# A change to a kernel

A Trainium2 kernel in raw Bass. Each change is traced through the code before it is run; then its result is given, and at the end why.

## The inputs

From the reference program:

~~~python
D_MODEL = 2048
BATCH = 1
SEQ = 128
DEPTH = 1
DEC_BATCH = 1
DEC_SEQ = 256
PAST_LEN = 128
GRID_W = 64
D_MIX = D_MODEL
GLA_WIDTH = D_MIX // 2
GLA_HEADS = 4
GLA_DV = GLA_WIDTH // GLA_HEADS
GLA_DK = GLA_DV // 2
GLA_KDIM = GLA_HEADS * GLA_DK
GLA_RANK = 16
GLA_TAU = 16.0
GLA_CHUNK = 64
HY_WIDTH = D_MIX - GLA_WIDTH
HY_ORDER = 2
HY_SHORT = 3
HY_BANDS = 16
HY_PE_DIM = 1 + 2 * HY_BANDS
HY_FILTER_HIDDEN = 64
HY_TARGET = 1e-2
HY_FAST_PCT = 0.3
HY_SLOW_PCT = 1.5
N_GROUPS = 4
EXP_PER_GROUP = 4
N_EXPERTS = N_GROUPS * EXP_PER_GROUP
TOP_K_IN_GROUP = 2
D_EXPERT = D_MODEL // 4
N_IN_COLS = 2 * GLA_KDIM + 2 * GLA_WIDTH + 2 * GLA_RANK + (HY_ORDER + 1) * HY_WIDTH
EPS = 1e-6
kernel_name = 'hybrid_gla_hyena_hmoe_diffusion_step'
~~~

The reference program's inputs, by name, type and shape:

~~~text
x_prompt: float32 [1, 128, 2048]
x_sample: float32 [1, 256, 2048]
c: float32 [1, 2048]
state_gla_fwd: float32 [1, 1, 4, 128, 256]
state_gla_bwd: float32 [1, 1, 4, 128, 256]
c_ctx: float32 [2048]
w_ada: float32 [1, 2048, 12288]
b_ada: float32 [1, 12288]
g_pre_mix: float32 [1, 2048]
g_post_mix: float32 [1, 2048]
g_pre_ffn: float32 [1, 2048]
g_post_ffn: float32 [1, 2048]
w_in: float32 [1, 2048, 6176]
w_dec_f: float32 [1, 16, 512]
b_dec_f: float32 [1, 512]
w_dec_b: float32 [1, 16, 512]
b_dec_b: float32 [1, 512]
g_gla: float32 [1, 256]
hy_conv_w: float32 [1, 3, 3072]
hy_conv_b: float32 [1, 3072]
hy_w1: float32 [1, 33, 64]
hy_b1: float32 [1, 64]
hy_w2: float32 [1, 64, 64]
hy_b2: float32 [1, 64]
hy_w3: float32 [1, 64, 4096]
hy_freq: float32 [1, 64]
hy_bias: float32 [1, 2, 1024]
g_hy: float32 [1, 1024]
w_out: float32 [1, 2048, 2048]
w_router_grp: float32 [1, 2048, 4]
b_router_grp: float32 [1, 4]
w_router_exp: float32 [1, 2048, 16]
b_router_exp: float32 [1, 16]
w_exp_gate: float32 [1, 16, 2048, 512]
w_exp_up: float32 [1, 16, 2048, 512]
w_exp_down: float32 [1, 16, 512, 2048]
~~~

## The kernel

This version passes the check below. Parts that the changes do not touch are left out, as marked.

~~~python
import math
from contextlib import ExitStack
import numpy as np
import concourse.bass as bass
from concourse import mybir
F32 = mybir.dt.float32
I32 = mybir.dt.int32
ALU = mybir.AluOpType
ACT = mybir.ActivationFunctionType
AX = mybir.AxisListType
P = 128
D = 2048
KT = D // P
SEQ, DEC = 128, 256
NT = (SEQ + DEC) // P
TOK = NT * P
COND = [0, 1, 1]
# ... lines 18 to 22 left out
HALF = HYW // 2
# ... lines 24 to 26 left out
NE = NG * EPG
DE = 512
EPS = 1e-6
NCOL = 512
COL_Q, COL_K, COL_V, COL_G = 0, 512, 1024, 2048
COL_LR, COL_HY = 3072, 3104
SLOT = 4096
RING = 3
BLK = 64
# ... lines 36 to 89 left out
class Engine:
    def __init__(self, eng, step_sem):
        self.e, self.step, self.n, self.last = eng, step_sem, {}, None
    def op(self, ins, sem=None):
        sem = self.step if sem is None else sem
        ins.then_inc(sem, 1)
        self.n[sem.name] = self.n.get(sem.name, 0) + 1
        self.last = (sem, self.n[sem.name])
    def sync(self):
        self.e.wait_ge(*self.last)
ARENA = 26112
MIX = 6144
AT_ARENA = RING * SLOT
AT_HT = AT_ARENA + ARENA
AT_MOD = AT_HT + KT * TOK
AT_GAIN = AT_MOD + 6 * NCOL
MEM = AT_GAIN + 4 * NCOL
MOE_SLOTS = [0, SLOT, 2 * SLOT, 20480, 30720, 12288, 16384, 34816, 38912]
LOADS_A_EXPERT = 6
def build(nc, T):
    ctx = ExitStack()
    with ctx:
        def sb(name, shape, dt=F32):
            return ctx.enter_context(nc.sbuf_tensor("s_" + name, shape, dt))
        sems = {}
        def S(name):
            if name not in sems:
                sems[name] = ctx.enter_context(nc.semaphore(name))
            return sems[name]
        mem = sb("mem", [P, MEM])
        ring_mem = mem[:, 0:AT_ARENA]
        arena = mem[:, AT_ARENA:AT_HT]
        hT = mem[:, AT_HT:AT_MOD].rearrange("p (k t) -> p k t", k=KT)
        mod = mem[:, AT_MOD:AT_GAIN].rearrange("p (q n) -> p q n", q=6)
        gain = mem[:, AT_GAIN:MEM].rearrange("p (q n) -> p q n", q=4)
        base = sb("base", [P, 4 * P + 32])
        masks = sb("masks", [P, 2, P], I32)
        ones = sb("ones", [P, P])
        reset = sb("reset", [P, TOK])
        attm = sb("attm", [P, 2, 2, P])
        sT = sb("sT", [P, KT, 32])
        modT = sb("modT", [P, 2, 2, KT])
        colA = sb("colA", [P, 50])
        colB = sb("colB", [P, 96])
# ... lines 134 to 139 stand in the diff
        tab_i = sb("tab_i", [P, MAXB + 2 + NE], I32)
        idx_i = sb("idx_i", [BLK, 1], I32)
        ident, tri = base[:, 0:P], base[:, P:2 * P]
        sel = base[:, 2 * P:4 * P].rearrange("p (c m) -> p c m", c=2)
        total = base[:, 4 * P:4 * P + 32]
        ps = ctx.enter_context(nc.psum_tensor("ps", [P, 8, NCOL], F32))
        def region(start, *shape, rows=P):
            n = int(np.prod(shape))
            assert start + n <= ARENA, (start, n)
            v = arena[0:rows, start:start + n]
# ... lines 150 to 152 left out
            sizes = dict(zip(names, shape))
            return v.rearrange(f"p ({' '.join(names)}) -> p {' '.join(names)}", **sizes)
        x_sb = region(2 * MIX, NT, D)
        y_sb = region(3 * MIX, NT, D)
        h_tm = region(0, NT, D)
        w1s = region(24576, HID, rows=PE_DIM)
        w2s = region(24640, HID, rows=HID)
        pe_sb = region(24704, TOK, rows=PE_DIM)
        ftmp = region(25088, 2, TOK, rows=HID)
# ... lines 162 to 221 left out
        y_dram = nc.dram_tensor("y_slots", [NE * BLK + 3 * DEC, D], F32).ap()
        gate_dram = nc.dram_tensor("gate_rows", [2, D], F32).ap()
        tok_dram = nc.dram_tensor("tok_of_slot", [(MAXB + 1) * BLK, 1], I32).ap()
        x_rows = [T["x_prompt"][0], T["x_sample"][0, 0:P], T["x_sample"][0, P:2 * P]]
        out_rows = [T["y_prompt"][0], T["y_sample"][0, 0:P], T["y_sample"][0, P:2 * P]]
        uses, used = {}, {b: [] for b in range(8)}
        def nth_read(reader, key):
            names = used[uses[key][0]]
            return sum(reader in uses[k][1] for k in names[:uses[key][2]])
        def wait_read(eng, reader, key):
            eng.wait_ge(S(f"free_{reader}{uses[key][0]}"), nth_read(reader, key))
        def take(pe, bank, key, readers=("dve",)):
            assert key not in uses, key
            if used[bank]:
                for r in uses[used[bank][-1]][1]:
                    wait_read(pe, r, used[bank][-1])
            uses[key] = (bank, readers, len(used[bank]) + 1)
            used[bank].append(key)
        def filled(key):
            return S(f"full{uses[key][0]}")
        def read(eng, key):
            bank, _, nth = uses[key]
            eng.wait_ge(S(f"full{bank}"), nth)
            return bank
# ... lines 246 to 258 stand in the diff
                ins.then_inc(S("ring_used"), 1)
                released.append((S("ring_used"), n))
            else:
                ins.then_inc(filled(key), 1)
                released.append((filled(key), uses[key][2]))
        def w_block(w, row0, col0):
            return w[row0:row0 + 8 * P, col0:col0 + NCOL].rearrange("(k p) n -> p k n", p=P)
        w_ada, w_in, w_out = T["w_ada"][0], T["w_in"][0], T["w_out"][0]
        SCAN = [[(0, None, 0), (1, 0, 1), (2, 2, 3), (3, 3, 4), (4, 4, 5)],
                [(1, None, 0), (0, 0, 1), (5, 2, 3), (4, 3, 4), (3, 4, 5)]]
# ... lines 269 to 276 stand in the diff
        def _(pe):
            mm, tr = nc.tensor.matmul, nc.tensor.transpose
            pe.wait_ge(S("in_base"), 16)
            pe.wait_ge(S("in_rowsA"), 16 * 6)
            take(pe, 5, "colA")
            tr(ps[:, 5, 0:50], rowsA, ident[0:50, 0:50]).then_inc(filled("colA"), 1)
            pe.wait_ge(S("in_rowsB"), 32)
            take(pe, 4, "colB")
            tr(ps[:, 4, 0:96], rowsB, ident[0:96, 0:96]).then_inc(filled("colB"), 1)
# ... lines 286 to 291 stand in the diff
                ada_at[0] += 1
                w = next_slot(pe, w_ada[k * P:(k + 1) * P, third * SLOT:(third + 1) * SLOT])
                for n in range(8):
                    bank, j = ADA_BANK + n // 4, n % 4
                    key = ADA_KEYS[third * 2 + n // 4]
                    if k == 0 and j == 0:
                        take(pe, bank, key)
                    m = mm(ps[32 * j:32 * j + 32, bank, :], sT[:, k, :], w[:, n, :], start=(k == 0),
                           stop=(k == KT - 1), skip_group_check=True)
                    if k == KT - 1 and n == 3:
                        m.then_inc(filled(key), 1)
                slot_done(m, key if k == KT - 1 else None)
            def x_turn(kt):
                take(pe, kt % 2, f"xT{kt}", ("act",))
                for t in range(NT):
                    m = tr(ps[:, kt % 2, t * P:(t + 1) * P], h_tm[:, t, kt * P:(kt + 1) * P], ident)
                m.then_inc(filled(f"xT{kt}"), 1)
            pe.wait_ge(S("sT_ready"), 2)
            for k in range(KT):
                ada_step()
                if k == KT - 8:
                    pe.wait_ge(S("hid_ready"), 1)
                    take(pe, 3, "hid2")
                    mm(ps[0:HID, 3, 0:TOK], w2s, ftmp[:, 1, :], start=True, stop=True).then_inc(filled("hid2"), 1)
                    pe.wait_ge(S("x_scaled"), NT)
                if KT - 8 <= k < KT - 1:
                    for kt in range(3 * (k - KT + 8), min(KT, 3 * (k - KT + 8) + 3)):
                        x_turn(kt)
            def mod_columns(q, bank):
                take(pe, bank, f"modT{q}")
                for m_ in range(4):
                    m = tr(ps[:, bank, m_ * P:(m_ + 1) * P], mod[:, q, m_ * P:(m_ + 1) * P], ident)
                m.then_inc(filled(f"modT{q}"), 1)
            wait_read(pe, "dve", ADA_KEYS[0])
# ... lines 326 to 333 stand in the diff
                    for m_ in range(n):
                        bk = f"{key}_{m_}"
                        if kh == 0:
                            take(pe, banks[m_], bk, readers)
                        for k in range(8):
                            kk = kh * 8 + k
                            if key == "q" and m_ == 0:
                                pe.wait_ge(S("h_modulated"), kk + 1)
                            if kind == "fm":
                                m = mm(ps[:, banks[m_], 0:TOK], v[:, k, m_ * P:(m_ + 1) * P], hT[:, kk, :],
                                       start=(kk == 0), stop=(kk == KT - 1))
                            else:
                                m = mm(ps[:, banks[m_], :], hT[:, kk, m_ * P:(m_ + 1) * P], v[:, k, :],
                                       start=(kk == 0), stop=(kk == KT - 1))
# ... lines 348 to 358 stand in the diff
                j = k % 4
                m = mm(ps[32 * j:32 * j + 32, 4, 0:TOK], wlr[:, k, :], hT[:, k, :], start=(k < 4), stop=(k >= KT - 4),
                       skip_group_check=True)
            m.then_inc(filled("lr"), 1)
            wait_read(pe, "act", "lr")
            pe.wait_ge(S("in_dec"), 128)
            for d in range(2):
                for h in range(HEADS):
# ... lines 367 to 375 stand in the diff
                    take(pe, 4 + t % 2, f"ks{d}{t}", ("act",))
# ... lines 377 to 384 stand in the diff
                for i in range(5):
                    for d in range(2):
                        c = SCAN[d][i][0]
                        r = CHUNK * (c % 2)
                        take(pe, 4 - d, f"upd{h}{i}{d}")
                        m = mm(ps[:, 4 - d, 0:DV], ksT[d][r:r + CHUNK, c // 2, h * DK:(h + 1) * DK],
                               vtm[r:r + CHUNK, c // 2, h * DV:(h + 1) * DV], start=True, stop=True)
                        m.then_inc(filled(f"upd{h}{i}{d}"), 1)
            def gla_scores(h, t):
                take(pe, 5, f"att{h}{t}")
                for d in range(2):
                    m = mm(ps[:, 5, d * P:(d + 1) * P], Bb[d][:, h, t * P:(t + 1) * P],
                           Pb[d][:, h, t * P:(t + 1) * P], start=True, stop=True)
                m.then_inc(filled(f"att{h}{t}"), 1)
            def gla_output(h, t):
                take(pe, t, f"o{h}{t}", ("act", "dve"))
# ... lines 401 to 404 left out
                for d in range(2):
                    mm(ps[:, t, 0:DV], attm[:, t % 2, d, :], vtm[:, t, h * DV:(h + 1) * DV], start=(d == 0),
                       stop=False, skip_group_check=True)
                inter = [(d, c) for d in range(2) for c in (2 * t, 2 * t + 1) if c in STATE_IN[d]]
                for d, c in inter:
                    r = CHUNK * (c % 2)
                    m = mm(ps[r:r + CHUNK, t, 0:DV], Pb[d][:, h, c * CHUNK:(c + 1) * CHUNK],
                           Sst[:, d, STATE_IN[d][c], :], start=False, stop=(d, c) == inter[-1],
                           skip_group_check=True)
                m.then_inc(filled(f"o{h}{t}"), 1)
# ... lines 415 to 421 left out
            def hy_turn(hb, part):
                wait_read(pe, "dve", f"hy{hb}{part}_3")
                for t in range(NT):
# ... lines 425 to 428 left out
                    m.then_inc(filled(key), 1)
            def transform(src, rows, tiles, key, bank, readers):
# ... lines 431 to 434 left out
                m.then_inc(filled(key), 1)
            def filter_taps(ho):
# ... lines 437 to 439 left out
                for t in range(NT):
                    for d in range(2):
                        take(pe, 4 + d, f"f{ho}{t}{d}")
                        mm(ps[:, 4 + d, :], hdn[:, t * P:(t + 1) * P], w3[:, d, :], start=True,
                           stop=True).then_inc(filled(f"f{ho}{t}{d}"), 1)
            def filter_norms(ho):
                pe.wait_ge(S("absf_ready"), NT * (ho + 1))
                for s, q in enumerate(SEQS):
                    take(pe, 4 + s, f"norm{ho}{s}")
                    for t in q["tiles"]:
                        m = mm(ps[:, 4 + s, :], ones[:, :], fs[:, t, :], start=(t == q["tiles"][0]),
                               stop=(t == q["tiles"][-1]))
                    m.then_inc(filled(f"norm{ho}{s}"), 1)
            def filter_spectrum(ho):
# ... lines 454 to 456 left out
                nth = 0
                for q in SEQS:
                    for r in q["re"]:
                        transform(lambda t: fs[:, t, :], r, q["tiles"], f"G{ho}{r}", 4 + nth % 2, ("act",))
                        nth += 1
                    for r in q["im"]:
                        transform(lambda t: ff[:, t, 0, :], r, q["tiles"], f"G{ho}{r}", 4 + nth % 2, ("act",))
                        nth += 1
            def long_conv(ho):
# ... lines 466 to 468 left out
                nth = 0
                for q in SEQS:
                    for re, im in zip(q["re"], q["im"]):
                        for r in (re, im):
# ... lines 473 to 480 stand in the diff
                    for t in q["tiles"]:
                        take(pe, t, f"c{ho}{t}")
                        for r in rows:
# ... lines 484 to 494 stand in the diff
                else:
                    filter_spectrum(ho)
# ... lines 497 to 503 stand in the diff
                    take(pe, kt % 4, f"yT{g}{kt}", ("act",))
                    for t in range(NT):
                        src = gtm[:, t, kt * P:(kt + 1) * P] if g == 0 else \
                            z2[:, t, kt // 4, (kt % 4) * P:(kt % 4 + 1) * P]
                        m = tr(ps[:, kt % 4, t * P:(t + 1) * P], src, ident)
                    m.then_inc(filled(f"yT{g}{kt}"), 1)
# ... lines 510 to 520 stand in the diff
                    key, bank = f"h2T{t}{g}", (0, 1, 2, 4)[g]
                    take(pe, bank, key, ("act" if g % 2 == 0 else "dve",))
                    for i in range(4):
                        kt = 4 * g + i
                        m = tr(ps[:, bank, i * P:(i + 1) * P], h_tm[:, t, kt * P:(kt + 1) * P], ident)
                    m.then_inc(filled(key), 1)
# ... lines 527 to 529 left out
            take(pe, 5, "routerT", ("act",))
            for k in range(KT):
                j = k % 4
                m = mm(ps[32 * j:32 * j + 32, 5, 0:TOK], wr[:, k, :], hT[:, k, :], start=(k < 4), stop=(k >= KT - 4),
                       skip_group_check=True)
            m.then_inc(filled("routerT"), 1)
            def turn_back(t):
                for g in range(4):
                    key, bank = f"h2{t}{g}", (0, 1, 2, 4)[g]
                    take(pe, bank, key, ("act",))
                    for i in range(4):
                        m = tr(ps[:, bank, i * P:(i + 1) * P], hT[:, 4 * g + i, t * P:(t + 1) * P], ident)
                    m.then_inc(filled(key), 1)
# ... lines 543 to 545 left out
            for t in range(NT):
                m = mm(ps[:, 6, t * 32:t * 32 + 32], rT[:, t * P:(t + 1) * P], total, start=True, stop=True,
                       skip_group_check=True)
            m.then_inc(filled("router"), 1)
# ... lines 550 to 560 left out
            m.then_inc(filled("rank"), 1)
# ... lines 562 to 570 left out
            for j in range(LOADS_A_EXPERT):
                pe.sem_inc(S(f"used{j}"), 1)
            pe.sem_inc(S("x_turns"), 1)
# ... lines 574 to 578 left out
            def expert_block(e, b):
                pe.wait_ge(S("he_ready"), b + 1)
                pe.wait_ge(S("x_turned"), b * 2 + 2)
                for kh in range(2):
                    for which in range(2):
                        weights_in(e, 2 * kh + which)
                    for k in range(8):
                        for which in range(2):
# ... lines 587 to 589 left out
                            if k == 7:
                                m.then_inc(S(f"used{2 * kh + which}"), 1)
# ... lines 592 to 602 left out
                for kh in range(2):
# ... lines 604 to 610 left out
                    m.then_inc(S(f"used{4 + kh}"), 1)
# ... lines 612 to 620 left out
            for c in range(2):
                for j in range(4):
                    key = f"gate1{j}{c}"
                    take(pe, 4 * c + j, key)
                    mm(ps[:, 4 * c + j, :], sel[32 * j:32 * j + 2, c, :], mod[32 * j:32 * j + 2, 5, :],
                       start=True, stop=True).then_inc(filled(key), 1)
        @block.sync
        def _(sp):
            sp.dma_start(rowsA[0:16, :], T["c_ctx"].rearrange("(k p) -> k p", p=P)).then_inc(S("in_rowsA"), 16)
            sp.dma_start(rowsA[16:32, :], T["c"][0].rearrange("(k p) -> k p", p=P)).then_inc(S("in_rowsA"), 16)
            sp.dma_start(rowsA[32:40, :], T["g_hy"][0].rearrange("(k p) -> k p", p=P)).then_inc(S("in_rowsA"), 16)
            sp.dma_start(rowsA[40:42, :], T["g_gla"][0].rearrange("(k p) -> k p", p=P)).then_inc(S("in_rowsA"), 16)
# ... lines 633 to 645 stand in the diff
                    w = (wu, wg)[j % 2][e].rearrange("(p k) n -> p k n", k=KT)[:, 8 * (j // 2):8 * (j // 2) + 8, :]
                else:
                    w = wd[e].rearrange("(p k) n -> p k n", k=4)[:, 2 * (j - 4):2 * (j - 4) + 2, :]
# ... lines 649 to 655 stand in the diff
            sp.wait_ge(S("x2_ready"), NT)
            load_weights(0, 4)
            for t in range(NT):
                wait_read(sp, "act", f"h2{t}3")
                sp.dma_start(h_dram[t * P:(t + 1) * P, :], h_tm[:, t, :]).then_inc(S("h_stored"), 16)
            sp.wait_ge(filled("router"), uses["router"][2])
            load_weights(1, 1)
            load_weights(1, 2)
            sp.wait_ge(S("h_stored"), 16 * NT)
            load_weights(0, 5)
            load_weights(1, 0)
            sp.wait_ge(S("tables_ready"), 1)
            for e in range(NE):
                done = sp.value_load(tab_i[0:1, MAXB + 2 + e:MAXB + 3 + e], min_val=1, max_val=MAXB)
                for j in range(LOADS_A_EXPERT):
                    later = LOADS_A_EXPERT * e + j + len(MOE_SLOTS)
                    if later < LOADS_A_EXPERT * NE:
                        sp.wait_ge(S(f"used{j}"), done + 1)
                        sp.nop(nofuse=True)
                        load_weights(*divmod(later, LOADS_A_EXPERT))
            for t in range(NT):
                sp.wait_ge(S("out_ready"), t + 1)
                sp.dma_start(out_rows[t], yga[t][0]).then_inc(S("out_done"), 16)
            sp.wait_ge(S("out_done"), 16 * NT)
        @block.gpsimd
        def _(pool):
            g = Engine(pool, S("pool_step"))
            g.op(nc.gpsimd.memset(sT[:, :, :], 0.0), S("sT_zero"))
            g.op(nc.gpsimd.memset(mod[:, :, :], 0.0), S("rows_zero"))
# ... lines 685 to 690 stand in the diff
            g.op(nc.gpsimd.iota(tok_i[:, :], [[P, NT]], base=0, channel_multiplier=1))
            g.sync()
            g.op(nc.gpsimd.memset(reset[:, :].rearrange("p (c s) -> p c s", s=CHUNK)[:, :, 0:1], 0.0), S("pool_const"))
            pool.wait_ge(S("rows_zero"), 2)
            bias = T["b_ada"][0].rearrange("(q j n) -> j q n", j=4, n=NCOL)
            for c in range(2):
                pool.dma_start(mod[c:P:32, :, :], bias).then_inc(S("in_rows"), 16)
            for i, name in enumerate(("g_pre_mix", "g_post_mix", "g_pre_ffn", "g_post_ffn")):
# ... lines 699 to 701 left out
            pool.dma_start(wlr, w_in[:, COL_LR:COL_LR + 2 * RANK].rearrange("(k p) n -> p k n", p=P)
# ... lines 703 to 710 left out
            for h in range(HEADS):
# ... lines 712 to 719 left out
                for d, name in enumerate(("new_fwd", "new_bwd")):
                    pool.dma_start(T[name][0, 0, h], Sst[:, d, 1, :]).then_inc(S("state_out"), 16)
            for i in range(3):
                rows = slice((NE * BLK) + i * DEC, (NE * BLK) + (i + 1) * DEC)
                pool.dma_start(y_dram[rows, :], T["x_sample"][0]).then_inc(S("y_filled"), 16)
# ... lines 725 to 728 left out
            for hb in range(2):
                for o in range(2):
                    ho = 2 * hb + o
                    cols = slice(hb * HALF, (hb + 1) * HALF)
                    if ho > 0:
                        pool.wait_ge(S("fsd_ready"), NT * ho)
                    if o == 0:
                        pool.dma_start(decay, T["k_decay"][:, :, cols]).then_inc(S("in_decay"), 16)
                    pool.dma_start(w3, w3v[:, :, o, cols]).then_inc(S("in_w3"), 16)
                    pool.dma_start(biasr[0:1, :], T["hy_bias"][0, o:o + 1, cols]).then_inc(S("in_bias"), 16)
            pool.wait_ge(S("mod_ready"), 2)
            for c in range(2):
# ... lines 741 to 746 stand in the diff
            wrg, wre = T["w_router_grp"][0], T["w_router_exp"][0]
            pool.dma_start(wr[:, :, 0:NG], wrg.rearrange("(k p) n -> p k n", p=P)).then_inc(S("in_router"), 16)
# ... lines 749 to 761 stand in the diff
                    pool.indirect_dma_start(
                        out=tok_dram, out_offset=bass.IndirectOffsetOnAxis(ap=slot_i[:, r, t:t + 1], axis=0),
                        in_=tok_i[:, t:t + 1], in_offset=None).then_inc(S("tok_set"), 16)
# ... lines 765 to 785 left out
        def _(act):
            a = Engine(act, S("act_step"))
            A = nc.scalar.activation
            def load(dst, src, sem):
                act.dma_start(dst, src).then_inc(S(sem), 16)
# ... lines 791 to 866 left out
            for hb, part, ho in HYENA_BLOCKS:
# ... lines 868 to 872 left out
                for m_ in range(4):
                    key, c = f"hy{hb}{part}_{m_}", part * 8 + hb * 4 + m_
                    b = read(act, key)
                    a.op(A(hyT[:, m_, :], ps[:, b, 0:TOK], ACT.Identity, bias=colB[:, 72 + c:73 + c],
                           scale=colB[:, 24 + c:25 + c]), freed("act", key))
# ... lines 878 to 948 left out
            act.sem_inc(S("y_read_act"), 1)
            act.sem_inc(S("y_stored"), 1)
            turned(2)
            with act.Fori(0, nblk) as b:
# ... lines 953 to 961 left out
                rows = y_dram[bass.ds(b * BLK, BLK), :].rearrange("r (a c n) -> r a c n", a=2, c=2)
                for c in range(2):
                    act.dma_start(rows[:, :, c, :], ysl[c * BLK:(c + 1) * BLK, :, :]).then_inc(S("y_stored"), 16)
# ... lines 965 to 970 left out
        def _(dve):
# ... lines 972 to 984 left out
            def sine_argument(key, bcol):
# ... lines 986 to 990 left out
                v.op(ve.tensor_scalar(n, u, 1 / (2 * math.pi), MAGIC, ALU.mult, ALU.add))
# ... lines 992 to 994 left out
                v.op(ve.scalar_tensor_tensor(out=u, in0=n, scalar=-TWO_PI_HI, in1=u, op0=ALU.mult, op1=ALU.add))
                v.sync()
                v.op(ve.scalar_tensor_tensor(out=u, in0=n, scalar=-TWO_PI_LO, in1=u, op0=ALU.mult, op1=ALU.add))
# ... lines 998 to 1001 left out
            def mod_row(q):
                b = read(dve, ADA_KEYS[q])
                dve.wait_ge(S("in_rows"), 16 * 10)
                v.op(ve.tensor_tensor(mod[:, q, :], mod[:, q, :], ps[:, b, :], ALU.add), freed("dve", ADA_KEYS[q]))
                if q % 3 == 0:
                    return
                v.sync()
                g = gain[:, {1: 0, 2: 1, 4: 2, 5: 3}[q], :]
                if q % 3 == 1:
                    v.op(ve.scalar_tensor_tensor(out=mod[:, q, :], in0=mod[:, q, :], scalar=1.0, in1=g, op0=ALU.add,
# ... lines 1012 to 1017 stand in the diff
            sine_argument("hid2", 1)
            mod_row(0)
            mod_row(1)
            def mod_columns(q, i):
                b = read(dve, f"modT{q}")
                v.op(ve.tensor_copy(modT[:, i, :, :].rearrange("p c (j m) -> p c j m", j=4),
                                    ps[:, b, :].rearrange("p (m j r) -> p r j m", m=4, j=4)[:, 0:2, :, :]),
                     freed("dve", f"modT{q}"))
            mod_columns(0, 0)
            mod_columns(1, 1)
            v.sync()
            wait_read(dve, "act", f"xT{KT - 1}")
            for kt in range(KT):
                for c, toks in ((0, slice(0, SEQ)), (1, slice(SEQ, TOK))):
# ... lines 1032 to 1037 stand in the diff
                    wait_read(dve, "act", f"la{d}{h}")
                    v.op(ve.tensor_scalar(Pb[d][:, h, :], ps[:, b, 0:TOK], colA[:, 42 + 4 * d + h:43 + 4 * d + h], 0.0,
                                          ALU.add, ALU.min), freed("dve", f"la{d}{h}"))
# ... lines 1041 to 1043 left out
            for d in range(2):
# ... lines 1045 to 1047 left out
                for h in range(HEADS):
                    s = slice(None, None, (1, -1)[d])
                    v.op(ve.tensor_tensor_scan(Bb[d][:, h, s], reset[:, :], Pb[d][:, h, s], 0.0, ALU.mult, ALU.add))
# ... lines 1051 to 1056 stand in the diff
                dve.wait_ge(S("decay_exp"), 3 * (d + 1))
                v.op(ve.tensor_copy(decs[:, d, :, :].rearrange("p h c -> p (h c)"), chunks(Pb[d])[:, :, LAST[d]]))
                v.sync()
                v.op(ve.scalar_tensor_tensor(out=Pb[d], in0=qf, scalar=DK ** -0.5, in1=Pb[d], op0=ALU.mult,
# ... lines 1061 to 1067 stand in the diff
                    if i == 1 and h > 0:
                        dve.wait_ge(S("state_out"), 32 * h)
                    if i == 2:
                        dve.wait_ge(S("in_s0"), 32 * (h + 1))
                    for d in range(2):
# ... lines 1073 to 1075 left out
                        if old is None:
                            v.op(ve.tensor_copy(Sst[:, d, new, :], upd), sem)
                        else:
                            v.op(ve.scalar_tensor_tensor(out=Sst[:, d, new, :], in0=Sst[:, d, old, :],
                                                         scalar=decs[:, d, h, c:c + 1], in1=upd, op0=ALU.mult,
                                                         op1=ALU.add), sem)
# ... lines 1082 to 1148 left out
            def long_conv(ho):
                wait_read(dve, "act", f"G{ho}5")
                for q in SEQS:
                    for re, im in zip(q["re"], q["im"]):
# ... lines 1153 to 1159 left out
                        v.op(ve.tensor_tensor(Yb[:, im, :], Yb[:, im, :], tB, ALU.add), S("Y_ready"))
# ... lines 1161 to 1165 left out
                    b = read(dve, f"c{ho}{t}")
                    dst = zx[:, 0, t, :] if ho % 2 == 0 else z2[:, t, ho // 2, :]
                    v.op(ve.tensor_tensor(dst, ps[:, b, :], zx[:, 1 + ho % 2, t, :], ALU.mult), freed("dve", f"c{ho}{t}"))
# ... lines 1169 to 1174 stand in the diff
                    gla_head(2 * part + 1)
                    if part == 1:
                        inverse_roots(8, NT * HEADS)
                        for t in range(NT):
                            for h in range(HEADS):
                                o, c = gtm[:, t, h * DV:(h + 1) * DV], 8 + t * HEADS + h
# ... lines 1181 to 1195 stand in the diff
                    for i in range(4):
                        kt = 4 * g + i
                        v.op(ve.tensor_scalar(hT[:, kt, t * P:(t + 1) * P], ps[:, b, i * P:(i + 1) * P],
                                              modT[:, 1, COND[t], kt:kt + 1], modT[:, 0, COND[t], kt:kt + 1],
                                              ALU.mult, ALU.add), freed("dve", f"h2T{t}{g}") if i == 3 else None)
            def norm_tile(t):
                wait_read(dve, "act", f"wo3_{t}")
                v.op(ve.tensor_reduce(stat[:, 24 + t:25 + t], stat[:, 36 + 4 * t:40 + 4 * t], AX.X, ALU.add),
                     S("squares_summed"))
                inverse_roots(24 + t, 1)
                if t == 0:
                    dve.wait_ge(S("in_x_again"), 16 * NT)
                v.op(ve.scalar_tensor_tensor(out=x_sb[:, t, :], in0=y_sb[:, t, :], scalar=stat[:, 24 + t:25 + t],
                                             in1=x_sb[:, t, :], op0=ALU.mult, op1=ALU.add), S("x2_ready"))
                if t == 2:
                    h_columns2(0)
# ... lines 1212 to 1219 stand in the diff
                    v.op(ve.tensor_tensor(y_sb[:, t, js], y_sb[:, t, js], ps[:, b, :], ALU.mult), freed("dve", f"wo{nb}_{t}"))
                    if nb == 3:
                        v.sync()
# ... lines 1223 to 1233 left out
            step(ve.tensor_tensor(r_log, lg, br.unsqueeze(1).to_broadcast([P, NT, NG + NE]), ALU.add), freed("dve", "router"))
# ... lines 1235 to 1298 left out
            for name in ("he_ready", "he_turned", "y_read_dve"):
                dve.sem_inc(S(name), 1)
# ... lines 1301 to 1340 left out
def kernel(**inputs):
# ... lines 1342 to 1346 left out
    T = {name: nc.dram_tensor("in_" + name, a.shape, mybir.dt.from_np(a.dtype), kind="ExternalInput").ap()
         for name, a in arrays.items()}
    for name, shape in _OUTS:
        T[name] = nc.dram_tensor("out_" + name, shape, F32, kind="ExternalOutput").ap()
# ... lines 1351 to 1353 left out
~~~

## The check

Each version is built for the chip and then run in the instruction-level simulator with its race detector on. The run must end, and the outputs must be finite and agree with the reference within bounds. A version can fail by a data race, a semaphore race, a deadlock, NaN or inf, wrong values, a read of memory that it has not written, or a refusal by the build. The simulator fills memory that was never written with NaN and refuses most reads of bytes that still belong to an earlier tile.

## Change 1, to the kernel above

~~~diff
--- before.py
+++ after.py
@@ -134,6 +134,7 @@
         hdn = sb("hdn", [HID, TOK])
         stat = sb("stat", [P, 64])
         decs = sb("decs", [P, 2, HEADS, NCH])
+        one_col = sb("one_col", [P, 2, 32])
         slot_i = sb("slot_i", [P, 2, NT], I32)
         wpair = sb("wpair", [P, 2, NT])
         tok_i = sb("tok_i", [P, NT], I32)
@@ -246,13 +247,15 @@
         def freed(reader, key):
             return S(f"free_{reader}{uses[key][0]}")
         loads, released = [], []
-        def slot_view(i):
-            return ring_mem[:, SLOT * (i % RING):SLOT * (i % RING + 1)]
+        def slot_view(slot):
+            return ring_mem[:, SLOT * slot:SLOT * (slot + 1)]
         def next_slot(pe, src):
             i = len(loads)
-            loads.append(src)
-            pe.wait_ge(S(f"ring{i % RING}"), 16 * (i // RING + 1))
-            return slot_view(i).rearrange("p (k n) -> p k n", k=8)
+            slot = i % RING if i < KT else (i - KT + 1) % 2
+            nth = 1 + sum(n == slot for n, _ in loads)
+            loads.append((slot, src))
+            pe.wait_ge(S(f"ring{slot}"), 16 * nth)
+            return slot_view(slot).rearrange("p (k n) -> p k n", k=8)
         def slot_done(ins, key=None):
             if key is None:
                 n = 1 + sum(s is S("ring_used") for s, _ in released)
@@ -269,8 +272,35 @@
         STATE_IN = [{1: 0, 2: 2, 3: 3, 4: 4, 5: 5}, {0: 0, 5: 2, 4: 3, 3: 4, 2: 5}]
         ADA_BANK = 6
         ADA_KEYS = ["ada0", "ada1", "ada2", "ada3", "ada4", "ada5"]
+        CHUNKS, PIECES = 16, 4
+        ADA_SUMS = {("q", 1): 0, ("k", 1): 1, ("v1", 0): 2, ("v1", 1): 3, ("g0", 0): 4, ("g0", 1): 5, ("g1", 0): 6,
+                    ("g1", 1): 7, ("hy00", 0): 8, ("hy00", 1): 9, ("hy01", 1): 10, ("wo0", 1): 11, ("wo1", 0): 12,
+                    ("wo1", 1): 13, ("wo2", 1): 14, ("wo3", 0): 15}
+        PIECES_AFTER = {1: 4, 2: 2, 4: 4, 5: 1, 6: 4, 7: 3, 8: 4, 9: 4, 10: 3, 11: 4, 12: 3, 13: 4, 14: 2, 15: 4,
+                        25: 4, 26: 4, 27: 2, 28: 2, 29: 4, 30: 2}
+        assert sum(PIECES_AFTER.values()) == CHUNKS * PIECES
+        def chunk_place(m):
+            return 2 + m // 4, m // 2 % 2, m % 2
+        def piece_src(n):
+            q, a, b = chunk_place(n // PIECES)
+            rows = n % PIECES * 4 * P
+            cols = q * D + 2 * a * NCOL
+            return w_ada[rows:rows + 4 * P, cols:cols + 2 * NCOL].rearrange("(k p) (j c) -> p k j c", p=P, c=NCOL)[
+                :, :, :, b * 256:(b + 1) * 256]
+        def piece_view(n):
+            at_ = 2 * SLOT + n % 2 * (SLOT // 2)
+            return mem[:, at_:at_ + SLOT // 2].rearrange("p (k n) -> p k n", k=4)
+        SUMS_AT = [AT_MOD if m % 2 == 0 or m in (1, 13) else AT_ARENA + (0 if m < 11 else MIX) for m in range(CHUNKS)]
+        def chunk_sums(m):
+            at_ = SUMS_AT[m]
+            return mem[:, at_:at_ + 2 * NCOL].rearrange("p (c n) -> p c n", c=2)
+        def wait_chunk_summed(eng, m):
+            if m % 4 == 3:
+                bank, _, nth = uses[ADA_KEYS[2 + m // 4]]
+                eng.wait_ge(S(f"full{bank}"), nth)
+            else:
+                eng.wait_ge(S("chunk_summed"), m + 1 - m // 4)
         HYENA_BLOCKS = [(0, 0, None), (0, 1, None), (0, 2, 0), (1, 1, 1), (1, 0, 2), (1, 2, 3)]
-        HYENA_ADA = [(1, 2), (1, 2), (0, 1), (0, 1), (0, 1), (0, 0)]
         TURNED = {c: f"zx{hb}{part}{NT - 1}" for hb, part, c in HYENA_BLOCKS if c is not None}
         block = ctx.enter_context(nc.Block())
         @block.tensor
@@ -286,6 +316,19 @@
             pe.wait_ge(S("in_mlp"), 16 * 6)
             take(pe, 3, "hid1")
             mm(ps[0:HID, 3, 0:TOK], w1s, pe_sb, start=True, stop=True).then_inc(filled("hid1"), 1)
+            def ada_sum(m):
+                q, a, b = chunk_place(m)
+                key, bank = ADA_KEYS[q], ADA_BANK + q % 2
+                if m % 4 == 0:
+                    take(pe, bank, key)
+                pe.wait_ge(S("chunk_ready"), m + 1)
+                for c in range(2):
+                    for j in range(2):
+                        r = 32 * (2 * a + j)
+                        mi = mm(ps[r:r + 32, bank, b * 256:(b + 1) * 256], one_col[:, c, :],
+                                chunk_sums(m)[:, c, j * 256:(j + 1) * 256], start=(c == 0), stop=(c == 1),
+                                skip_group_check=True)
+                mi.then_inc(filled(key) if m % 4 == 3 else S("chunk_summed"), 1)
             ada_at = [0]
             def ada_step():
                 third, k = divmod(ada_at[0], KT)
@@ -326,8 +369,7 @@
             mod_columns(0, 2)
             pe.wait_ge(S("mod_ready"), 1)
             mod_columns(1, 3)
-            def project(key, kind, w, col0, readers=("act",), ada=(0, 0), between=None,
-                        banks=(0, 1, 2, 3)):
+            def project(key, kind, w, col0, readers=("act",), between=None, banks=(0, 1, 2, 3)):
                 n = 4 if kind == "fm" else NT
                 for kh in range(2):
                     v = next_slot(pe, w_block(w, kh * 8 * P, col0))
@@ -348,11 +390,11 @@
                         if kh == 1 and m_ < n - 1:
                             m.then_inc(filled(bk), 1)
                     slot_done(m, bk if kh == 1 else None)
-                    for _ in range(ada[kh]):
-                        ada_step()
+                    if (key, kh) in ADA_SUMS:
+                        ada_sum(ADA_SUMS[key, kh])
                     if kh == 0 and between:
                         between()
-            project("q", "fm", w_in, COL_Q, ada=(1, 2))
+            project("q", "fm", w_in, COL_Q)
             pe.wait_ge(S("in_lr"), 16)
             take(pe, 4, "lr", ("act",))
             for k in range(KT):
@@ -367,9 +409,9 @@
                     take(pe, 4 + h % 2, f"la{d}{h}", ("act", "dve"))
                     mm(ps[:, 4 + h % 2, 0:TOK], wdec[:, d, h * DK:(h + 1) * DK], lrT,
                        start=True, stop=True).then_inc(filled(f"la{d}{h}"), 1)
-            project("k", "fm", w_in, COL_K, ada=(1, 2))
-            project("v0", "tm", w_in, COL_V, ada=(1, 2))
-            project("v1", "tm", w_in, COL_V + NCOL, ada=(1, 2))
+            project("k", "fm", w_in, COL_K)
+            project("v0", "tm", w_in, COL_V)
+            project("v1", "tm", w_in, COL_V + NCOL)
             for d in range(2):
                 pe.wait_ge(S("ks_ready"), d + 1)
                 for t in range(NT):
@@ -377,8 +419,8 @@
                     for h in range(HEADS):
                         m = tr(ps[:, 4 + t % 2, h * DK:(h + 1) * DK], Tb[d][:, h, t * P:(t + 1) * P], ident)
                     m.then_inc(filled(f"ks{d}{t}"), 1)
-            project("g0", "tm", w_in, COL_G, ada=(1, 2))
-            project("g1", "tm", w_in, COL_G + NCOL, ada=(1, 2))
+            project("g0", "tm", w_in, COL_G)
+            project("g1", "tm", w_in, COL_G + NCOL)
             def gla_updates(h):
                 wait_read(pe, "act", "ks12")
                 wait_read(pe, "act", "v1_2")
@@ -473,8 +515,6 @@
                             transform(lambda t: zx[:, 0, t, :], r, q["tiles"], f"Z{ho}{r}", (4, 5, 0, 1, 2, 3)[nth],
                                       ("dve",))
                             nth += 1
-                for _ in range((2, 2, 1, 0)[ho]):
-                    ada_step()
                 for s, q in enumerate(SEQS):
                     rows = q["re"] + q["im"]
                     pe.wait_ge(S("Y_ready"), 6 * ho + (2, 6)[s])
@@ -484,11 +524,11 @@
                             m = mm(ps[:, t, :], dft[:, INV[r, t], :], Yb[:, r, :], start=(r == rows[0]),
                                    stop=(r == rows[-1]))
                         m.then_inc(filled(f"c{ho}{t}"), 1)
-            for (hb, part, ho), ada in zip(HYENA_BLOCKS, HYENA_ADA):
+            for hb, part, ho in HYENA_BLOCKS:
                 if ho is not None:
                     filter_taps(ho)
                 project(f"hy{hb}{part}", "fm", w_in, COL_HY + part * HYW + hb * HALF, readers=("act", "dve"),
-                        ada=ada, between=None if ho is None else (lambda: filter_norms(ho)))
+                        between=None if ho is None else (lambda: filter_norms(ho)))
                 if ho is None:
                     gla_head(2 * part)
                     gla_head(2 * part + 1)
@@ -497,7 +537,6 @@
                 hy_turn(hb, part)
                 if ho is not None:
                     long_conv(ho)
-            assert ada_at[0] == 3 * KT
             for g in range(2):
                 pe.wait_ge(*((S("ygla_ready"), NT * HEADS), (S("yhy_ready"), NT))[g])
                 for kt in range(8):
@@ -510,11 +549,12 @@
             wait_read(pe, "act", "yT17")
             wait_read(pe, "dve", ADA_KEYS[3])
             mod_columns(3, 4)
-            pe.wait_ge(S("mod_ready"), 3)
-            mod_columns(4, 5)
             for nb in range(4):
+                if nb == 3:
+                    pe.wait_ge(S("mod_ready"), 3)
+                    mod_columns(4, 6)
                 project(f"wo{nb}", "tm", w_out, nb * NCOL, readers=("act", "dve"),
-                        banks=(0, 1, 2, 3) if nb % 2 == 0 else (3, 6, 7))
+                        banks=(0, 1, 2, 3) if nb % 2 == 0 else (3, 4, 5))
             for t in range(NT):
                 pe.wait_ge(S("x2_scaled"), t + 1)
                 for g in range(4):
@@ -633,13 +673,27 @@
             sp.dma_start(rowsA[42:46, :], T["b_dec_f"][0].rearrange("(k p) -> k p", p=P)).then_inc(S("in_rowsA"), 16)
             sp.dma_start(rowsA[46:50, :], T["b_dec_b"][0].rearrange("(k p) -> k p", p=P)).then_inc(S("in_rowsA"), 16)
             sp.dma_start(base[:, :], T["k_base"]).then_inc(S("in_base"), 16)
-            for i, src in enumerate(loads):
-                if i >= RING:
-                    sp.wait_ge(*released[i - RING])
-                v = slot_view(i)
+            pieces = [0]
+            def load_piece():
+                n = pieces[0]
+                pieces[0] += 1
+                if n < 2:
+                    sp.wait_ge(*released[max(i for i in range(KT) if loads[i][0] == 2)])
+                else:
+                    sp.wait_ge(S("piece_used"), n - 1)
+                v = piece_view(n).rearrange("p k (j c) -> p k j c", j=2)
+                for j in range(2):
+                    sp.dma_start(v[:, :, j, :], piece_src(n)[:, :, j, :]).then_inc(S(f"piece{n % 2}"), 16)
+            for i, (slot, src) in enumerate(loads):
+                before = [n for n in range(i) if loads[n][0] == slot]
+                if before:
+                    sp.wait_ge(*released[before[-1]])
+                v = slot_view(slot)
                 if len(src.shape) == 3:
                     v = v.rearrange("p (k n) -> p k n", k=8)
-                sp.dma_start(v, src).then_inc(S(f"ring{i % RING}"), 16)
+                sp.dma_start(v, src).then_inc(S(f"ring{slot}"), 16)
+                for _ in range(PIECES_AFTER.get(i - KT, 0)):
+                    load_piece()
             wu, wg, wd = T["w_exp_up"][0], T["w_exp_gate"][0], T["w_exp_down"][0]
             def load_weights(e, j):
                 if j < 4:
@@ -649,7 +703,10 @@
                 i = (LOADS_A_EXPERT * e + j) % len(MOE_SLOTS)
                 sp.dma_start(weights(e, j), w).then_inc(S(f"w{i}"), 16)
             for s in range(RING):
-                sp.wait_ge(*released[max(i for i in range(len(loads)) if i % RING == s)])
+                if s < 2:
+                    sp.wait_ge(*released[max(i for i in range(len(loads)) if loads[i][0] == s)])
+                else:
+                    sp.wait_ge(S("piece_used"), CHUNKS * PIECES)
                 load_weights(0, s)
             wait_read(sp, "dve", "c32")
             load_weights(0, 3)
@@ -685,6 +742,10 @@
             g.op(nc.gpsimd.memset(gain[:, :, :], 0.0), S("rows_zero"))
             g.op(nc.gpsimd.memset(wdec, 0.0), S("wdec_zero"))
             g.op(nc.gpsimd.memset(ones[:, :], 1.0))
+            g.op(nc.gpsimd.memset(one_col[:, :, :], 0.0))
+            g.sync()
+            for c in range(2):
+                g.op(nc.gpsimd.memset(one_col[:, c, c:c + 1], 1.0), S("one_col"))
             g.op(nc.gpsimd.memset(attm[:, :, :, :], 0.0))
             g.op(nc.gpsimd.memset(reset[:, :], 1.0))
             g.op(nc.gpsimd.memset(zero_i, TOK))
@@ -741,6 +802,13 @@
                 pool.dma_start(gate_dram[c].rearrange("(j n) -> j n", j=4), mod[c:P:32, 2, :]
                                ).then_inc(S("gate_rows"), 16)
             wait_read(pool, "dve", "c32")
+            for t in range(NT):
+                pool.dma_start(x_sb[:, t, :], x_rows[t]).then_inc(S("in_x_again"), 16)
+            pool.wait_ge(S("gate_rows"), 32)
+            wait_read(pool, "act", "yT17")
+            for t in range(NT):
+                pool.dma_start(y_sb[:, t, :], gate_dram[COND[t]:COND[t] + 1, :].broadcast_to([P, D])
+                               ).then_inc(S("in_gate"), 16)
             pool.wait_ge(S("mod_ready"), 4)
             g.op(nc.gpsimd.memset(wr, 0.0))
             g.sync()
@@ -749,13 +817,6 @@
             pool.dma_start(wr[:, :, NG:NG + NE], wre.rearrange("(k p) n -> p k n", p=P)).then_inc(S("in_router"), 16)
             pool.dma_start(br[:, 0:NG], T["b_router_grp"].broadcast_to([P, NG])).then_inc(S("in_router"), 16)
             pool.dma_start(br[:, NG:NG + NE], T["b_router_exp"].broadcast_to([P, NE])).then_inc(S("in_router"), 16)
-            for t in range(NT):
-                pool.dma_start(x_sb[:, t, :], x_rows[t]).then_inc(S("in_x_again"), 16)
-            pool.wait_ge(S("gate_rows"), 32)
-            wait_read(pool, "act", "yT17")
-            for t in range(NT):
-                pool.dma_start(y_sb[:, t, :], gate_dram[COND[t]:COND[t] + 1, :].broadcast_to([P, D])
-                               ).then_inc(S("in_gate"), 16)
             pool.wait_ge(S("slots_ready"), 1)
             for r in range(2):
                 for t in range(NT):
@@ -1012,6 +1073,26 @@
                                                  op1=ALU.mult), S("mod_ready"))
                 else:
                     v.op(ve.tensor_tensor(mod[:, q, :], mod[:, q, :], g, ALU.mult), S("mod_ready"))
+            def ada_chunk(m):
+                before = [i for i in range(m) if SUMS_AT[i] == SUMS_AT[m]]
+                if before:
+                    wait_chunk_summed(dve, before[-1])
+                for i in range(PIECES):
+                    n = PIECES * m + i
+                    dve.wait_ge(S(f"piece{n % 2}"), 32 * (n // 2 + 1))
+                    for k in range(4):
+                        for c in range(2):
+                            w, scale, o = piece_view(n)[:, k, :], sT[:, 4 * i + k, c:c + 1], chunk_sums(m)[:, c, :]
+                            if i + k == 0:
+                                v.op(ve.tensor_scalar(o, w, scale, None, ALU.mult))
+                            else:
+                                if c == 0:
+                                    v.sync()
+                                last = (k == 3 and c == 1)
+                                v.op(ve.scalar_tensor_tensor(out=o, in0=w, scalar=scale, in1=o, op0=ALU.mult, op1=ALU.add),
+                                     S("piece_used") if last else None)
+                v.sync()
+                dve.sem_inc(S("chunk_ready"), 1)
             inverse_roots(0, NT)
             for t in range(NT):
                 v.op(ve.tensor_scalar(h_tm[:, t, :], x_sb[:, t, :], stat[:, t:t + 1], None, ALU.mult), S("x_scaled"))
@@ -1032,6 +1113,7 @@
                     v.op(ve.tensor_scalar(hT[:, kt, toks], hT[:, kt, toks], modT[:, 1, c, kt:kt + 1],
                                           modT[:, 0, c, kt:kt + 1], ALU.mult, ALU.add),
                          S("h_modulated") if c == 1 else None)
+            ada_chunk(0)
             for d in range(2):
                 for h in range(HEADS):
                     b = read(dve, f"la{d}{h}")
@@ -1051,6 +1133,7 @@
                 v.sync()
                 last = chunks(Bb[d])[:, :, LAST[d]:LAST[d] + 1].to_broadcast([P, HEADS * NCH, CHUNK])
                 v.op(ve.tensor_tensor(chunks(Tb[d]), last, chunks(Bb[d]), ALU.subtract), S("decay_sums"))
+            ada_chunk(1)
             wait_read(dve, "act", "q_3")
             wait_read(dve, "act", "k_3")
             for d in range(2):
@@ -1061,7 +1144,10 @@
                                              op1=ALU.mult))
                 v.op(ve.tensor_tensor(Bb[d], kf, Bb[d], ALU.mult))
                 v.op(ve.tensor_tensor(Tb[d], kf, Tb[d], ALU.mult), S("ks_ready"))
-            mod_row(2)
+            for m in range(2, 10):
+                ada_chunk(m)
+                if m == 5:
+                    mod_row(2)
             mod_row(3)
             def state_updates(h):
                 for i in range(5):
@@ -1169,6 +1255,8 @@
             for hb, part, ho in HYENA_BLOCKS:
                 if ho is not None:
                     filters(ho)
+                elif part == 1:
+                    ada_chunk(10)
                 short_conv(hb, part)
                 if ho is None:
                     gla_head(2 * part)
@@ -1181,15 +1269,11 @@
                                 v.op(ve.tensor_scalar(o, o, stat[:, c:c + 1], None, ALU.mult), S("ygla_ready"))
                 else:
                     long_conv(ho)
-                if ho == 2:
-                    mod_row(4)
-                    mod_row(5)
             inverse_roots(20, NT)
             for t in range(NT):
                 z = z2[:, t, :, :].rearrange("p a b -> p (a b)")
                 v.op(ve.tensor_scalar(z, z, stat[:, 20 + t:21 + t], None, ALU.mult), S("yhy_ready"))
             mod_columns(3, 0)
-            mod_columns(4, 1)
             def h_columns2(t):
                 for g in (1, 3):
                     b = read(dve, f"h2T{t}{g}")
@@ -1212,8 +1296,19 @@
                 inverse_roots(28 + t, 1)
                 v.op(ve.tensor_scalar(h_tm[:, t, :], x_sb[:, t, :], stat[:, 28 + t:29 + t], None, ALU.mult),
                      S("x2_scaled"))
+            ada_chunk(11)
+            ada_chunk(12)
             dve.wait_ge(S("in_gate"), 16 * NT)
             for nb in range(4):
+                if nb == 1:
+                    mod_row(4)
+                    ada_chunk(13)
+                if nb == 2:
+                    ada_chunk(14)
+                    ada_chunk(15)
+                if nb == 3:
+                    mod_columns(4, 1)
+                    mod_row(5)
                 js = slice(nb * NCOL, (nb + 1) * NCOL)
                 for t in range(NT):
                     b = read(dve, f"wo{nb}_{t}")
~~~

### Trace

1. Hunks in order.
- New SBUF tensor `one_col` [128,2,32].
- `slot_view`/`next_slot`: three slots for loads 0..15, then slots 1,0,1,0…
- Tables `ADA_SUMS`, `PIECES_AFTER`, `SUMS_AT`; helpers for pieces and chunk sums; `HYENA_ADA` removed.
- PE: `ada_sum` into banks 6/7 replaces `ada_step` inside `project` and `long_conv`. modT4 moves to bank 6 before `wo3`; odd `wo` use banks (3,4,5).
- SP: `load_piece` on `piece0/1`; release waits per slot; MoE slot 2 waits `piece_used` 64.
- Pool: `one_col` memsets; the `x_sb`/`y_sb` loads move ahead of `mod_ready` 4.
- DVE: `ada_chunk` inserted at 16 places; `mod_row(4)`, `mod_row(5)` and `mod_columns(4,1)` move into the `wo` loop.

2. Space. `MEM` = 44544+3072+2048 = 49664 words = 198656 B. Then base 2176, masks 1024, ones 512, reset 1536, attm 2048, sT 2048, modT 256, colA 200, colB 384, hdn 1536, stat 256, decs 192, slot_i/wpair/tok_i 60 and one_col 256 give 211140. `tab_i` and `idx_i` add about 200, as `MAXB` is not printed. The Trainium skill gives 224 − 16 KiB, about 208 KiB, so roughly 1.5 KB stays free.

3. Ring. There are 16 ada loads and 16 projects × 2 = 32 more, L0..L31. L0 uses slot 1, whose previous load is 13; L1 uses slot 0, previous 15. `nth = 1 + sum(...)` counts loads of that slot, and SP waits `released[before[-1]]`. Slot 2 is last used by load 14, which `released[max(...)]` names. No slot is reloaded early.

4. Pieces. `PIECES_AFTER` sums to 46 by L15 and 18 more by L30: 64. Piece n overwrites piece n-2 and waits `piece_used` n-1, the count after piece n-2. Each piece is two DMAs adding 32 to `piece{n%2}`; DVE waits `32 * (n // 2 + 1)`. Can piece n+2 fill in for a half-landed piece n? It is issued only after DVE used n, which needed the full 32. The destination is [128,4,256] against the same source shape; columns q·2048+(2a+j)·512+b·256 match.

5. DVE accumulation. First trip: two `tensor_scalar` writes, c=0 and 1, to disjoint sums. From k=1 on, `v.sync()` before c=0 waits on the c=1 op of the previous k, and ScalarE/VectorE queues are strict FIFO, so both prior writes have landed. At a piece boundary `last` is (`piece_used`, n), also right. The scalar `sT` has no direct DVE wait, but `mod_row(0)` reads a PE result made after `pe.wait_ge(S("sT_ready"), 2)`. `chunk_ready` is a sequencer increment, covered by the preceding `v.sync()`.

6. Reuse of sums. m even, 1 and 13 use `AT_MOD`, that is mod rows q=0,1. Their last readers are the PE transposes modT0/modT1, which DVE has read before chunk 0. Chunk 1 waits for sum 0: `chunk_summed` ≥ 1. Chunk 12 waits for sum 10: 11−2 = 9, and sums 0..10 without 3 and 7 number 9. Chunk 14 waits for 13: 14−3 = 11, right. Chunk 5 waits for 3 through `full6`. Chunks 3,5,7,9 use arena 0..1023, where `h_tm` is dead after xT15. What else lives there during GLA is left out. Chunks 11 and 15 use arena 6144..7167; `load_weights(0,3)` covers arena 8192..12287, no overlap. MoE slot 16384 does overlap, but is loaded after `h_stored`, well past sum 15.

7. PE sum. M=32, K=128, N=256 fp32, output at partition 64a+32j, columns b·256. c=0 starts and c=1 adds, with `one_col[:, c, c]` selecting row c. The Trainium skill's PSUM page says a start clears bits, not data, over the bank × quadrant. Does b=1's start destroy b=0? Its group has already ended, so its data stays. All four quadrants and both halves are written before `mod_row` reads `ps[:, b, :]`.

8. `one_col` has no PE wait by name. Who orders it? The first memset is followed by `g.sync()`, then the two ones. A later iota and `g.sync()` precede pool's bias DMAs on `in_rows`; each Q7 core works in order, so iota's completion covers the memsets. DVE waits `in_rows` 160 in `mod_row(0)`, then raises `chunk_ready`, which PE waits for. The chain closes it.

9. Deadlock, early part. After L1 come pieces 0..3, needing only chunk 0, which DVE reaches without L2. Chunk 1 needs pieces 6,7 after L4; L4 needs L2's release, and PE at sum 1 has finished L3. Piece 9 waits for 8 uses, chunk 1's end. Middle: pieces 18..21 after L8; piece 18 waits for piece 16 of chunk 4, which needs sum 2 after L6. Piece 38 after L13 waits for piece 36 of chunk 9, which needs sum 7 after L11. Pieces 42..45 after L15 need chunk 10, which DVE starts after heads 0 and 1, whose PE work precedes `hy01`. Sum 8 takes bank 6 after `mod_row(2)`, placed after chunk 5.

10. Deadlock, late part. Piece 46 after L25 needs chunk 11, which follows modT3, made before `wo0`. Piece 50 after L26 needs chunk 12 and sum 10. Piece 54 after L27 needs chunk 13: `in_gate`, the `wo0` reads, sum 11 (after L25) and sum 12 (after L26) are all available. Piece 58 after L29 needs chunk 14: `wo1` reads and sum 13 after L27. Chunk 15 needs sum 11 only. Pieces 62,63 follow L30, and PE's sum 15 stands after L30's product. PE's `mod_ready` 3 before `wo3` comes from `mod_row(4)` at nb=1; `mod_row(5)` at nb=3 follows modT4. No cycle.

11. Pool. `in_gate` now precedes `mod_ready` 4; left behind it, DVE at nb=0 would have waited for nb=3. `x_sb` keeps its `c32` wait, `y_sb` keeps `gate_rows` and `yT17`. `wr` is written after `mod_ready` 4, hence after every chunk sum.

12. Banks. `wo1` takes 3,4,5 through `take`, bank 4's last user being modT3, read by DVE already. modT4 takes bank 6 after ada4's read; ada5 is in bank 7. The hyena stage's printed banks are 0..5, so partial ada4 in bank 6 survives.

13. Weighing: no printed line yields a fault. The riskiest access is the odd chunk sums in arena 0..1023 while GLA and `hyT` buffers, whose places are left out, fill; printed ordering there is `wait_chunk_summed` and the dead `h_tm`. The riskiest order, the SP–DVE–PE triangle, is closed by `sp.wait_ge(S("piece_used"), n - 1)` with the tables. The forecast is a pass.

Verdict before the run: it passes the check (chance of passing: 80 in 100).

### Result

The version passed the check. It also gave the right result on a Trainium2 chip.

## Why change 1 passed

A near version failed with a data race:

~~~text
RaceCondition: Single-core race (core 0)
WRITE(s_mem) without proper synchronization with prior op READ(s_mem) which is PE instruction #345, but this WRITE is only synchronized with PE instructions through #344.
Prior Instruction I-486 :  PE Matmult wait:S[chunk_ready]>=2 out=[dt.float32@ps_set+3328:[[4096, 32], [1, 256]]] in=[dt.float32@s_mem_set+44544:[[49664, 128], [1, 256]], dt.float32@s_one_col_set:[[64, 128], [1, 32]]] start_tensor_calc=True stop_tensor_calc=False tile_size=(128, 32) tile_position=(0, 0) 
[cut]
~~~

From that version to this one:

~~~diff
--- before.py
+++ after.py
@@ -291,8 +291,7 @@
             at_ = 2 * SLOT + n % 2 * (SLOT // 2)
             return mem[:, at_:at_ + SLOT // 2].rearrange("p (k n) -> p k n", k=4)
+        SUMS_AT = [AT_MOD if m % 2 == 0 or m in (1, 13) else AT_ARENA + (0 if m < 11 else MIX) for m in range(CHUNKS)]
         def chunk_sums(m):
-            if m % 2 == 0 or m in (1, 13):
-                return mod[:, 0:2, :]
-            at_ = AT_ARENA + (0 if m < 11 else MIX)
+            at_ = SUMS_AT[m]
             return mem[:, at_:at_ + 2 * NCOL].rearrange("p (c n) -> p c n", c=2)
         def wait_chunk_summed(eng, m):
@@ -1076,8 +1075,7 @@
                     v.op(ve.tensor_tensor(mod[:, q, :], mod[:, q, :], g, ALU.mult), S("mod_ready"))
             def ada_chunk(m):
-                if m >= 2:
-                    wait_chunk_summed(dve, m - 2)
-                if m in (1, 13):
-                    wait_chunk_summed(dve, m - 1)
+                before = [i for i in range(m) if SUMS_AT[i] == SUMS_AT[m]]
+                if before:
+                    wait_chunk_summed(dve, before[-1])
                 for i in range(PIECES):
                     n = PIECES * m + i
~~~

`SUMS_AT` puts chunks 0, 1 and 2 all at `AT_MOD`, word 44544. DVE must not start chunk 2 until PE has read chunk 1's sums. This version takes `before = [i for i in range(m) if SUMS_AT[i] == SUMS_AT[m]]`, which is [0, 1] for m = 2. It therefore waits for sum 1, `chunk_summed` ≥ 2.

The near version waited for m − 2 and added m − 1 only for m in (1, 13). At m = 2 that is sum 0, `chunk_summed` ≥ 1. The message names the unprotected read: I-486 waits `chunk_ready` ≥ 2, reads `s_mem_set+44544` and writes `ps_set+3328`, which is bank 6, column 256. That is sum 1's first matmul. The text of the write is cut; it is likely chunk 2's first `tensor_scalar`. The near version's chunk 14 had the same gap: it waited for sum 12 while chunk 13 held `AT_MOD` (not run). Here it waits for sum 13, `chunk_summed` ≥ 11.

The deciding rule comes from the message: a write must be ordered after the previous read of those bytes. The skill's overview also calls unsynchronised access by parallel engines a real hazard.

The trace in hindsight. The forecast was right. Step 6 carried it: it checked the reuse waits for chunks 1, 5, 12 and 14 with correct counts. It passed over chunk 2 against sum 1, the very pair the near version broke, and step 13 named the arena sums as the riskiest access instead.

Step 1 is false in "inserted at 16 places": the diff adds nine call lines of `ada_chunk`, which make 16 chunks.

The arena contents during GLA rested on left-out lines, and step 2's "about 200" bytes on the unprinted `MAXB`. The pass settles for the simulator that neither breaks; the correct chip result agrees.

To carry over. When buffers are shared by an irregular schedule, list for every writer, the exceptions' successors included, the latest earlier user of the same address, and check that the wait names that user rather than a fixed distance back.
